# Recurrence stage: construction of the head-masked key and beta operands on Pool, with related semaphore waits on PE, Act and Pool

A Trainium2 kernel in raw Bass, reviewed for correctness before it was run.

## The reference

~~~python
import jax, jax.numpy as jnp
from jax import lax
import numpy as np
D_MODEL = 1024
BATCH = 1
SEQ = 512
DEPTH = 2
N_A = DEPTH // 2
N_B = DEPTH - N_A
D_FF = 2816
NORM_EPS = 1e-6
RW_HEAD_DIM = 64
RW_HEADS = D_MODEL // RW_HEAD_DIM
LORA_DECAY = 64
LORA_ICLR = 64
LORA_GATE = 160
RW_GN_EPS = 64e-5
NSA_HEADS = 16
NSA_GROUPS = 4
HEADS_PER_GROUP = NSA_HEADS // NSA_GROUPS
HEAD_DIM = D_MODEL // NSA_HEADS
L_CMP = 32
D_CMP = 16
L_SEL = 64
N_SEL = 16
WINDOW = 512
CMP_HIDDEN = 256
Q_BLK = 32
ROPE_THETA = 10000.0
FORCE_SCORE = 1e6
NEG_INF = -1e30
kernel_name = 'rwkv7_nsa_yoco_macaron'
def rmsnorm(x, g):
    x32 = x.astype(jnp.float32)
    y = x32 * lax.rsqrt(jnp.mean(x32 * x32, axis=-1, keepdims=True) + NORM_EPS)
    return y.astype(x.dtype) * g
def swiglu(x, w_gate, w_up, w_down):
    return (jax.nn.silu(x @ w_gate) * (x @ w_up)) @ w_down
def rope(x, pos):
    half = x.shape[-1] // 2
    inv = ROPE_THETA ** (-jnp.arange(half, dtype=jnp.float32) / half)
    ang = pos.astype(jnp.float32)[:, None] * inv[None, :]
    cos = jnp.cos(ang)[None, :, None, :].astype(x.dtype)
    sin = jnp.sin(ang)[None, :, None, :].astype(x.dtype)
    x1, x2 = x[..., :half], x[..., half:]
    return jnp.concatenate([x1 * cos - x2 * sin, x2 * cos + x1 * sin], axis=-1)
def masked_softmax(logits, mask):
    p = jax.nn.softmax(jnp.where(mask, logits.astype(jnp.float32), NEG_INF), axis=-1)
    return jnp.where(mask, p, 0.0)
def rwkv7_time_mix(x, mu, w_rkv, w0, w_lora_a, w_lora_b, a0, a_lora_a, a_lora_b,
                   g_lora_a, g_lora_b, k_k, k_a, r_k, gn_w, gn_b, w_o):
    B, S, D = x.shape
    H, N = RW_HEADS, RW_HEAD_DIM
    xx = jnp.pad(x, ((0, 0), (1, 0), (0, 0)))[:, :-1] - x
    x_r, x_w, x_k, x_v, x_a, x_g = [x + xx * mu[i] for i in range(6)]
    rkv = jnp.einsum('cbsd,cde->cbse', jnp.stack([x_r, x_k, x_v]), w_rkv)
    r, k, v = rkv[0], rkv[1], rkv[2]
    w = -jax.nn.softplus(-(w0 + jnp.tanh(x_w @ w_lora_a) @ w_lora_b)) - 0.5
    decay = jnp.exp(-jnp.exp(w.astype(jnp.float32)))
    a = jax.nn.sigmoid(a0 + (x_a @ a_lora_a) @ a_lora_b)
    g = jax.nn.sigmoid(x_g @ g_lora_a) @ g_lora_b
    kk = (k * k_k).reshape(B, S, H, N).astype(jnp.float32)
    kk = kk / jnp.maximum(jnp.sqrt(jnp.sum(kk * kk, axis=-1, keepdims=True)), 1e-12)
    k = k * (1.0 + (a - 1.0) * k_a)
    heads = lambda t: t.reshape(B, S, H, N)
    r, k, v, a, decay = heads(r), heads(k), heads(v), heads(a), heads(decay)
    def step(state, inp):
        r_t, w_t, k_t, v_t, kk_t, a_t = inp
        sa = jnp.einsum('bhij,bhj->bhi', state, -kk_t)
        state = (state * w_t[:, :, None, :]
                 + sa[..., None] * (kk_t * a_t)[:, :, None, :]
                 + v_t[..., :, None] * k_t[..., None, :])
        return state, jnp.einsum('bhij,bhj->bhi', state, r_t)
    seq_first = lambda t: jnp.moveaxis(t.astype(jnp.float32), 1, 0)
    state0 = jnp.zeros((B, H, N, N), jnp.float32)
    _, y = lax.scan(step, state0, (seq_first(r), seq_first(decay), seq_first(k),
                                    seq_first(v), seq_first(kk), seq_first(a)))
    y = jnp.moveaxis(y, 0, 1)
    mean = jnp.mean(y, axis=-1, keepdims=True)
    var = jnp.mean((y - mean) ** 2, axis=-1, keepdims=True)
    y = ((y - mean) * lax.rsqrt(var + RW_GN_EPS)).reshape(B, S, D).astype(x.dtype) * gn_w + gn_b
    bonus = jnp.sum(r * k * r_k, axis=-1, keepdims=True) * v
    y = y + bonus.reshape(B, S, D)
    return (y * g) @ w_o
def nsa_shared_kv(x, kv_norm, kv_w, kv_k_norm, cmp_pos_k, cmp_k_w1, cmp_k_w2,
                  cmp_pos_v, cmp_v_w1, cmp_v_w2):
    B, S, _ = x.shape
    G, dh = NSA_GROUPS, HEAD_DIM
    h = rmsnorm(x, kv_norm)
    kv = (h @ kv_w).reshape(B, S, 6, G, dh)
    k_cmp_tok, v_cmp_tok, k_sel, v_sel, k_win, v_win = [kv[:, :, i] for i in range(6)]
    pos = jnp.arange(S)
    k_sel = rope(rmsnorm(k_sel, kv_k_norm[1]), pos)
    k_win = rope(rmsnorm(k_win, kv_k_norm[2]), pos)
    n_cmp = (S - L_CMP) // D_CMP + 1
    idx = jnp.arange(n_cmp)[:, None] * D_CMP + jnp.arange(L_CMP)[None, :]
    def compress(tok, pos_emb, w1, w2):
        blocks = tok[:, idx] + pos_emb[:, None, :]
        blocks = jnp.moveaxis(blocks, 3, 2).reshape(B, n_cmp, G, L_CMP * dh)
        return jax.nn.gelu(blocks @ w1) @ w2
    k_cmp = rmsnorm(compress(k_cmp_tok, cmp_pos_k, cmp_k_w1, cmp_k_w2), kv_k_norm[0])
    v_cmp = compress(v_cmp_tok, cmp_pos_v, cmp_v_w1, cmp_v_w2)
    return k_cmp, v_cmp, k_sel, v_sel, k_win, v_win
def nsa_attention(h, shared, w_q, q_norm, w_o):
    k_cmp, v_cmp, k_sel, v_sel, k_win, v_win = shared
    B, S, _ = h.shape
    H, G, HPG, dh = NSA_HEADS, NSA_GROUPS, HEADS_PER_GROUP, HEAD_DIM
    qg = h @ w_q
    q = rmsnorm(qg[..., :H * dh].reshape(B, S, H, dh), q_norm)
    q_rot = rope(q, jnp.arange(S))
    gates = jax.nn.sigmoid(qg[..., H * dh:].reshape(B, S, H, 3))
    n_blk = S // Q_BLK
    nsel = S // L_SEL
    n_top = min(N_SEL, nsel)
    n_cmp = k_cmp.shape[1]
    scale = dh ** -0.5
    lpad = L_CMP // D_CMP - 1
    stride = L_SEL // D_CMP
    span = stride + lpad
    lim = stride * (nsel - 1) + 1
    rpad = stride * (nsel - 1) + span - lpad - n_cmp
    kb_sel = jnp.transpose(k_sel.reshape(B, nsel, L_SEL, G, dh), (0, 3, 1, 2, 4))
    vb_sel = jnp.transpose(v_sel.reshape(B, nsel, L_SEL, G, dh), (0, 3, 1, 2, 4))
    k_win_pad = jnp.pad(k_win, ((0, 0), (WINDOW, 0), (0, 0), (0, 0)))
    v_win_pad = jnp.pad(v_win, ((0, 0), (WINDOW, 0), (0, 0), (0, 0)))
    cmp_end = jnp.arange(n_cmp) * D_CMP + L_CMP - 1
    blk = jnp.arange(nsel)
    bi = jnp.arange(B)[:, None, None, None]
    gi = jnp.arange(G)[None, None, :, None]
    def to_blocks(t):
        return jnp.moveaxis(t.reshape(B, n_blk, Q_BLK, G, HPG, t.shape[-1]), 1, 0)
    def attend(args):
        qc, qrc, gc, ci = args
        s0 = ci * Q_BLK
        t = s0 + jnp.arange(Q_BLK)
        lc = jnp.einsum('bqghd,bngd->bqghn', qc, k_cmp) * scale
        p_cmp = masked_softmax(lc, (cmp_end[None, :] <= t[:, None])[None, :, None, None, :])
        o_cmp = jnp.einsum('bqghn,bngd->bqghd', p_cmp.astype(v_cmp.dtype), v_cmp)
        imp = jnp.pad(jnp.sum(p_cmp, axis=3), ((0, 0), (0, 0), (0, 0), (lpad, rpad)))
        p_slc = imp[..., 0:lim:stride]
        for o in range(1, span):
            p_slc = p_slc + imp[..., o:o + lim:stride]
        cur = t // L_SEL
        forced = (blk[None, :] == 0) | (blk[None, :] == cur[:, None]) | (blk[None, :] == cur[:, None] - 1)
        future = blk[None, :] * L_SEL > t[:, None]
        score = jnp.where(forced[None, :, None, :], FORCE_SCORE, p_slc)
        score = jnp.where(future[None, :, None, :], -1.0, score)
        _, sel = lax.top_k(score, n_top)
        kg = kb_sel[bi, gi, sel].reshape(B, Q_BLK, G, n_top * L_SEL, dh)
        vg = vb_sel[bi, gi, sel].reshape(B, Q_BLK, G, n_top * L_SEL, dh)
        tok = (sel[..., None] * L_SEL + jnp.arange(L_SEL)).reshape(B, Q_BLK, G, n_top * L_SEL)
        ls = jnp.einsum('bqghd,bqgkd->bqghk', qrc, kg) * scale
        p_sel = masked_softmax(ls, (tok <= t[None, :, None, None])[:, :, :, None, :])
        o_sel = jnp.einsum('bqghk,bqgkd->bqghd', p_sel.astype(vg.dtype), vg)
        kw = lax.dynamic_slice_in_dim(k_win_pad, s0, WINDOW + Q_BLK, axis=1)
        vw = lax.dynamic_slice_in_dim(v_win_pad, s0, WINDOW + Q_BLK, axis=1)
        kpos = s0 - WINDOW + jnp.arange(WINDOW + Q_BLK)
        mw = (kpos[None, :] <= t[:, None]) & (kpos[None, :] > t[:, None] - WINDOW) & (kpos[None, :] >= 0)
        lw = jnp.einsum('bqghd,bkgd->bqghk', qrc, kw) * scale
        p_win = masked_softmax(lw, mw[None, :, None, None, :])
        o_win = jnp.einsum('bqghk,bkgd->bqghd', p_win.astype(vw.dtype), vw)
        return gc[..., 0:1] * o_cmp + gc[..., 1:2] * o_sel + gc[..., 2:3] * o_win
    o = lax.map(attend, (to_blocks(q), to_blocks(q_rot), to_blocks(gates), jnp.arange(n_blk)))
    o = jnp.moveaxis(o, 0, 1).reshape(B, S, H * dh)
    return o @ w_o
def setup_inputs(seed: int = 0) -> dict:
    key = jax.random.key(seed)
    ks = iter(jax.random.split(key, 64))
    nrm = lambda shape, s: jax.random.normal(next(ks), shape, jnp.float32) * s
    uni = lambda shape, lo, hi: jax.random.uniform(next(ks), shape, jnp.float32, lo, hi)
    D, H, dh, G = D_MODEL, NSA_HEADS, HEAD_DIM, NSA_GROUPS
    return {
        'x': nrm((BATCH, SEQ, D), 1.0),
        'norm_ffn1': 1.0 + nrm((DEPTH, D), 0.02),
        'ffn1_w_gate': nrm((DEPTH, D, D_FF), D ** -0.5),
        'ffn1_w_up': nrm((DEPTH, D, D_FF), D ** -0.5),
        'ffn1_w_down': nrm((DEPTH, D_FF, D), D_FF ** -0.5),
        'norm_mix': 1.0 + nrm((DEPTH, D), 0.02),
        'norm_ffn2': 1.0 + nrm((DEPTH, D), 0.02),
        'ffn2_w_gate': nrm((DEPTH, D, D_FF), D ** -0.5),
        'ffn2_w_up': nrm((DEPTH, D, D_FF), D ** -0.5),
        'ffn2_w_down': nrm((DEPTH, D_FF, D), D_FF ** -0.5),
        'rw_mu': uni((N_A, 6, D), 0.0, 1.0),
        'rw_w_rkv': nrm((N_A, 3, D, D), D ** -0.5),
        'rw_w0': uni((N_A, D), -5.0, 1.0),
        'rw_w_lora_a': nrm((N_A, D, LORA_DECAY), D ** -0.5),
        'rw_w_lora_b': nrm((N_A, LORA_DECAY, D), 0.1 * LORA_DECAY ** -0.5),
        'rw_a0': nrm((N_A, D), 0.1),
        'rw_a_lora_a': nrm((N_A, D, LORA_ICLR), D ** -0.5),
        'rw_a_lora_b': nrm((N_A, LORA_ICLR, D), 0.5 * LORA_ICLR ** -0.5),
        'rw_g_lora_a': nrm((N_A, D, LORA_GATE), D ** -0.5),
        'rw_g_lora_b': nrm((N_A, LORA_GATE, D), LORA_GATE ** -0.5),
        'rw_k_k': 0.85 + nrm((N_A, D), 0.05),
        'rw_k_a': 1.0 + nrm((N_A, D), 0.05),
        'rw_r_k': nrm((N_A, RW_HEADS, RW_HEAD_DIM), 0.1),
        'rw_gn_w': 1.0 + nrm((N_A, D), 0.02),
        'rw_gn_b': nrm((N_A, D), 0.02),
        'rw_w_o': nrm((N_A, D, D), D ** -0.5),
        'kv_norm': 1.0 + nrm((D,), 0.02),
        'kv_w': nrm((D, 6 * G * dh), D ** -0.5),
        'kv_k_norm': 1.0 + nrm((3, dh), 0.02),
        'cmp_pos_k': nrm((L_CMP, dh), 0.5),
        'cmp_k_w1': nrm((L_CMP * dh, CMP_HIDDEN), (L_CMP * dh) ** -0.5),
        'cmp_k_w2': nrm((CMP_HIDDEN, dh), CMP_HIDDEN ** -0.5),
        'cmp_pos_v': nrm((L_CMP, dh), 0.5),
        'cmp_v_w1': nrm((L_CMP * dh, CMP_HIDDEN), (L_CMP * dh) ** -0.5),
        'cmp_v_w2': nrm((CMP_HIDDEN, dh), CMP_HIDDEN ** -0.5),
        'nsa_w_q': nrm((N_B, D, H * dh + 3 * H), D ** -0.5),
        'nsa_q_norm': 1.0 + nrm((N_B, dh), 0.02),
        'nsa_w_o': nrm((N_B, H * dh, D), (H * dh) ** -0.5),
    }
def reference(x, norm_ffn1, ffn1_w_gate, ffn1_w_up, ffn1_w_down, norm_mix, norm_ffn2,
              ffn2_w_gate, ffn2_w_up, ffn2_w_down, rw_mu, rw_w_rkv, rw_w0, rw_w_lora_a,
              rw_w_lora_b, rw_a0, rw_a_lora_a, rw_a_lora_b, rw_g_lora_a, rw_g_lora_b,
              rw_k_k, rw_k_a, rw_r_k, rw_gn_w, rw_gn_b, rw_w_o, kv_norm, kv_w, kv_k_norm,
              cmp_pos_k, cmp_k_w1, cmp_k_w2, cmp_pos_v, cmp_v_w1, cmp_v_w2,
              nsa_w_q, nsa_q_norm, nsa_w_o):
    shared = None
    for l in range(DEPTH):
        x = x + 0.5 * swiglu(rmsnorm(x, norm_ffn1[l]), ffn1_w_gate[l], ffn1_w_up[l], ffn1_w_down[l])
        h = rmsnorm(x, norm_mix[l])
        if l < N_A:
            i = l
            x = x + rwkv7_time_mix(h, rw_mu[i], rw_w_rkv[i], rw_w0[i], rw_w_lora_a[i], rw_w_lora_b[i],
                                   rw_a0[i], rw_a_lora_a[i], rw_a_lora_b[i], rw_g_lora_a[i],
                                   rw_g_lora_b[i], rw_k_k[i], rw_k_a[i], rw_r_k[i], rw_gn_w[i],
                                   rw_gn_b[i], rw_w_o[i])
        else:
            i = l - N_A
            x = x + nsa_attention(h, shared, nsa_w_q[i], nsa_q_norm[i], nsa_w_o[i])
        x = x + 0.5 * swiglu(rmsnorm(x, norm_ffn2[l]), ffn2_w_gate[l], ffn2_w_up[l], ffn2_w_down[l])
        if l == N_A - 1:
            shared = nsa_shared_kv(x, kv_norm, kv_w, kv_k_norm, cmp_pos_k, cmp_k_w1, cmp_k_w2,
                                   cmp_pos_v, cmp_v_w1, cmp_v_w2)
    return x
_drawn_inputs = setup_inputs
def setup_inputs(seed=0):
    import zlib
    import numpy as np
    out = dict(_drawn_inputs(seed))
    spreads = {}
    factors = {'norm_ffn1': 4.227,
     'norm_mix': 2.701,
     'norm_ffn2': 5.664,
     'rw_w_lora_a': 8.0,
     'rw_w_lora_b': 8.0,
     'rw_k_k': 3.475,
     'rw_gn_w': 5.846,
     'rw_gn_b': 5.019,
     'kv_norm': 8.0,
     'kv_k_norm': 8.0,
     'nsa_q_norm': 8.0,
     'cmp_pos_v': 4.232}
    for name, (base, spread) in spreads.items():
        noise = np.random.default_rng([zlib.crc32(name.encode()), seed]).standard_normal(out[name].shape)
        drawn = base * np.exp(spread * noise) if base else spread * noise
        out[name] = __import__('jax').numpy.asarray(drawn.astype(out[name].dtype))
    for name, factor in factors.items():
        out[name] = (out[name] * factor).astype(out[name].dtype)
    return out
~~~

## The kernel before

This version failed with a data race:

~~~text
RaceCondition: Serialization hazard (Pool instruction with Q7 core 0 writing SBUF partitions 64-79 then Pool instruction with Q7 core 4 writing SBUF partitions 64-79): the earlier instruction is Pool instruction #126 and engine Pool is only synchronized with Pool instructions through #124 when the current instruction issues; two Q7 cores both reading, or both writing, the same 16 SBUF partitions at the same time can corrupt data and hang the Pool engine (seen on trn2 hardware). Make the Pool engine wait for the earlier instruction's completion before it issues the current one.
Earlier instruction:
I-6338 :  PL Memset out=[dt.float32@kz0_rec_set+32768:[[512, 64], [1, 512]]] mode=Const constant=0 
Current instruction:
I-6344 :  PL TensorScalarPtr out=[dt.float32@kk0_rec_set:[[512, 128], [1, 512]]] in=[dt.float32@k_rec_set:[[512, 128], [1, 512]], dt.float32@cur0_rec_set+2:[[8, 128], [1, 1]]] op0=AluOpType.mult reverse0=False op1=AluOpType.bypass reverse1=False apply_transpose=False is_tensor_scalar_addr=False is_scalar_tensor_tensor=False is_tensor_tensor_scan=False negate_second_output=False  update:S[pk_rec]++1
~~~

Parts that the change does not touch are left out, as marked.

~~~python
from contextlib import ExitStack
import numpy as np
import concourse.bass as bass
from concourse import mybir
ALU = mybir.AluOpType
ACT = mybir.ActivationFunctionType
AX = mybir.AxisListType
F32 = mybir.dt.float32
F32R = mybir.dt.float32r
P = 128
T = 512
D = 1024
ND = D // P
F = 2816
NF = F // P
KMAX = 8
SLOTS = 4
EPS = 1e-6
GN_EPS = 64e-5
def fp(view):
    return view.bitcast(F32)
VECTORS = ["norm_ffn1", "norm_mix", "norm_ffn2", "kv_norm", "rw_mu", "rw_w0", "rw_a0", "rw_k_k", "rw_k_a",
           "rw_r_k", "rw_gn_w", "rw_gn_b"]
class Core:
    def __init__(self, nc, ctx, ins, consts):
        self.nc, self.ins, self.consts = nc, ins, consts
        sb = lambda name, shape, dt=F32: ctx.enter_context(nc.sbuf_tensor(name, shape, dt))
# ... lines 28 to 46 left out
def open_stage(core, ctx, tag, names):
    nc = core.nc
    s = {n: nc.alloc_semaphore(f"{n}_{tag}") for n in names}
    sb = lambda name, shape, dt=F32: ctx.enter_context(nc.sbuf_tensor(f"{name}_{tag}", shape, dt))
    ps = lambda name, shape: ctx.enter_context(nc.psum_tensor(f"{name}_{tag}", shape, F32))
    return s, sb, ps
def close_stage(core, s):
# ... lines 54 to 59 left out
    for sem in s.values():
        nc.release_semaphore(sem)
# ... lines 62 to 85 left out
FFN_SEMS = ["raw0", "raw1", "raw2", "raw3", "w_free", "w_hi", "w_ready", "rstd", "h_lo", "h_hi", "h32", "sq",
# ... lines 87 to 228 left out
PASSES = [("r", 0, ND), ("lw", 1, 1), ("k", 2, ND), ("la", 4, 1), ("v", 3, ND), ("lg", 5, 2)]
MAIN = ("r", "k", "v")
MIX_SEMS = ["raw0", "raw1", "raw2", "raw3", "w_free", "w_hi", "w_ready", "rstd", "h", "sq", "sq_used", "ms",
            "dx", "mix32", "mix_hi", "mix_lo", "out", "st0", "st1", "st2", "st3", "ready", "pad"]
def mix_project(core, tag, rkv, lora):
# ... lines 234 to 246 left out
    with ExitStack() as ctx:
# ... lines 248 to 280 left out
        def _(dve):
            dve.sem_inc(s["w_ready"], SLOTS)
            dve.sem_inc(s["ready"], 1)
            nc.vector.memset(h[:, :, 0:1], 0.0).then_inc(s["pad"], 1)
            dve.wait_ge(s["ms"], 1)
            nc.vector.reciprocal(rstd[:], ms[:]).then_inc(s["rstd"], 1)
# ... lines 287 to 291 left out
            dve.wait_ge(s["h"], ND)
            dve.wait_ge(s["pad"], 1)
            def mix_tile(name, m, slot, d):
                mu = core.vec("rw_mu", mu_row[name])
# ... lines 296 to 315 left out
        def _(act):
# ... lines 317 to 324 left out
            def round_tile(name, m, slot, d):
                act.wait_ge(s["mix32"], m + 1)
                act.wait_ge(s["ready"], 1)
                dst = mhi[:, buf[name], d] if isinstance(d, int) else flat(mhi[:, buf[name], one(d)])
                nc.scalar.activation(dst, mix32[:, slot], ACT.Copy).then_inc(s["mix_hi"], 1)
            for d in range(ND):
                round_tile("r", d, d % 4, d)
            for name, _, n in PASSES:
                def step(unit, slot, rounds, e, j):
# ... lines 334 to 337 left out
                    if name in MAIN:
# ... lines 339 to 343 left out
                        dst = rkv[MAIN.index(name)].rearrange("(e p) t -> e p t", p=P)[one(e)].rearrange("a p t -> p (a t)")
                        act.dma_start(dst, staged[:, turn]).then_inc(s[f"st{turn}"], 16)
                    else:
                        m = widths[name][j]
# ... lines 348 to 353 left out
        def _(pool):
# ... lines 355 to 357 left out
            def low_tile(name, m, slot, d):
# ... lines 359 to 362 left out
                else:
                    dst, hi = flat(mlo[:, buf[name], one(d)]), flat(fp(mhi[:, buf[name], one(d)]))
                nc.gpsimd.tensor_tensor(dst, mix32[:, slot], hi, ALU.subtract).then_inc(s["mix_lo"], 1)
            for d in range(ND):
                low_tile("r", d, d % 4, d)
# ... lines 368 to 393 left out
PAIR_EVENTS = {
# ... lines 395 to 402 left out
PARTS, FINISH_PARTS = 6, 3
C = 64
NC_ = T // C
NT = T // P
KAPPA = float(np.exp(-0.5))
LEVELS = (2, 4, 8, 16, 32)
LN_SCALE = 2.0 ** 16
W0H, A0H, KK, HKA, OKA, RK, GNW, GNB = range(8)
def recurrence(core, tag, rkv, lora, yhi, ylo):
    nc, ins = core.nc, core.ins
    with ExitStack() as ctx:
        s, sb, ps = open_stage(core, ctx, tag, list(PAIR_EVENTS) + ["ready", "consts", "pv"])
        def at(eng, p, name, k):
            eng.wait_ge(s[name], p * PAIR_EVENTS[name] + k)
        def plain(eng):
            eng.sem_inc(s["ready"], 1)
        def steps(eng, prepare, step, finish):
# ... lines 420 to 443 left out
        ctr, qs, q = sb("ctr", [P, NC_]), sb("qs", [P, NC_]), slots("q", [P, NC_])
        eex, ep, em = row("eex"), row("ep"), row("em")
        sqk, kk0, kf, kp, a1 = (row(n) for n in ("sqk", "kk0", "kf", "kp", "a1"))
        inv = sqk
        kk, beta = kk0, a1
        rk, bon, gsb = row("rk"), slots("bon", [P, T]), slots("gsb", [P, T])
        ar = slots("ar", [P, NT, 2, P])
        bt, kt = row("bt"), row("kt")
        bz = [sb(f"bz{h}", [P, T]) for h in range(2)]
        kz = [sb(f"kz{h}", [P, T]) for h in range(2)]
        vtok, btok, ktok = (slots(n, [P, NT, P]) for n in ("vtok", "btok", "ktok"))
        aw = slots("aw", [P, NT, 2, P])
        bl = [sb(f"bl{h}", [P, NT, 2, P]) for h in range(2)]
        kl = [sb(f"kl{h}", [P, NT, 2, P]) for h in range(2)]
# ... lines 458 to 469 left out
        def _(sp):
            for dst, name in ((masks, "c_masks"), (merge, "c_merge"), (first_level, "c_first")):
                sp.dma_start(dst[:], core.consts[name]).then_inc(s["consts"], 16)
            sp.dma_start(i64[:], core.consts["c_i64"]).then_inc(s["consts"], 16)
            def load(p, first):
                if not first:
                    at(sp, p - 1, "bon", 1)
                    at(sp, p - 1, "tilde", 4)
                    at(sp, p - 1, "pk", 4)
                    at(sp, p - 1, "sqk", 1)
                for c, dst in enumerate((r, k, v)):
                    src = rkv[c].rearrange("(e p) t -> e p t", p=P)[one(p)].rearrange("a p t -> p (a t)")
                    sp.dma_start(dst[:], src).then_inc(s["loaded"], 16)
                if not first:
                    at(sp, p - 1, "gsb", 1)
                cols = bass.ds(p * P, P)
                for dst, src in ((wb[:], ins["rw_w_lora_b"][0][:, cols]), (ab[:], ins["rw_a_lora_b"][0][:, cols]),
                                 (gb[:, 0], ins["rw_g_lora_b"][0][0:P, cols]),
                                 (gb[0:32, 1], ins["rw_g_lora_b"][0][P:P + 32, cols])):
                    sp.dma_start(dst, src).then_inc(s["lora_w"], 16)
            load(0, True)
            with sp.Fori(0, ND - 1) as i:
                load(i + 1, False)
        @block.tensor
        def _(pe):
            pe.wait_ge(s["consts"], 64)
            def prepare(p, slot, part):
                if part == 0:
                    at(pe, p, "lora_w", 64)
                    if not isinstance(p, int):
                        at(pe, p - 1, "nm", 2)
                        at(pe, p - 1, "aw", 1)
                    elif p:
                        pe.wait_ge(s["nm"], 2 * p)
                        pe.wait_ge(s["aw"], p)
                    nc.tensor.matmul(bank[:, 4], wb[:], lora["lw"][0:C, 0], start=True, stop=True).then_inc(s["zp"], 1)
                    nc.tensor.matmul(bank[:, 5], ab[:], lora["la"][0:C, 0], start=True, stop=True).then_inc(s["ap"], 1)
                if part == 1:
                    at(pe, p, "sqk", 1)
                    at(pe, p, "tw", 1)
                    nc.tensor.matmul(bank[:, 4], core.head_ones[:], sqk[:], start=True, stop=True).then_inc(s["ssk"], 1)
                    at(pe, p, "ta", 1)
                    nc.tensor.matmul(bank[:, 5], gb[:, 0], lora["lg"][:, 0], start=True, stop=False)
                    nc.tensor.matmul(bank[:, 5], gb[0:32, 1], lora["lg"][0:32, 1], start=False, stop=True).then_inc(s["gp"], 1)
                if part == 2:
                    at(pe, p, "loaded", 48)
                    at(pe, p, "clip", 1)
                    for t in range(NT):
                        mm = nc.tensor.transpose(bank[:, 4, t * P:(t + 1) * P], v[:, t * P:(t + 1) * P], core.ident[:])
                    mm.then_inc(s["vturn"], 1)
                if part == 3:
                    at(pe, p, "rk", 1)
                    at(pe, p, "gsb", 1)
                    nc.tensor.matmul(bank[:, 5], core.head_ones[:], rk[:], start=True, stop=True).then_inc(s["bsum"], 1)
                if part >= 4:
                    for n, src in ((0, ar[slot][:, :, 0]), (1, tiles(bt[:])), (2, tiles(kt[:]))):
                        if (n == 2) != (part == 5):
                            continue
                        at(pe, p, "tilde", 4)
                        at(pe, p, *(("vtok", 1), ("bon", 1), ("tok", 1))[n])
                        for t in range(NT):
                            mm = nc.tensor.transpose(bank[:, 4 + n % 2, t * P:(t + 1) * P], src[:, t], core.ident[:])
                        mm.then_inc(s["turn"], 1)
            def finish(p, slot, part):
                if part == 0:
                    at(pe, p, "ysb", 1)
                    nc.tensor.matmul(bank[:, 6], core.head_ones[:], ysb[:], start=True, stop=True).then_inc(s["mean"], 1)
                if part == 1:
                    at(pe, p, "sqy", 1)
                    nc.tensor.matmul(bank[:, 6], core.head_ones[:], sqy[:], start=True, stop=True).then_inc(s["var"], 1)
            def step(p, slot, first, last):
                A, V_, B_, K_ = ar[slot], vtok[slot], btok[slot], ktok[slot]
                at(pe, p, "tilde", 4)
                at(pe, p, "pad", 4)
                at(pe, p, "tok", 3)
                for h in range(2):
                    for n, rhs in enumerate((bz, kz)):
                        if h == 1:
                            at(pe, p, "bl" if n == 0 else "kl", 2)
# ... lines 549 to 552 left out
                        mm.then_inc(s["score"], 1)
                        if n == 0 and not first:
                            finish(p - 1, 1 - slot, h)
                    for t in range(NT):
# ... lines 557 to 565 left out
                for level in range(len(LEVELS)):
                    over = level == len(LEVELS) - 1
                    for h in range(2):
                        if level == 0:
                            at(pe, p, "x_init", 3 * h + 3)
                            at(pe, p, "nm", h + 1)
                            at(pe, p, "bl", 4)
                            if h == 0 and not first:
                                at(pe, p - 1, "lny", 1)
                        else:
# ... lines 576 to 578 left out
                        mm.then_inc(s["g_mm"], 1)
                    if not last:
                        prepare(p + 1, 1 - slot, level)
                    for h in range(2):
                        at(pe, p, "g", 2 * level + h + 1)
                        for t in range(NT):
                            cs = slice(t * P, (t + 1) * P)
                            mm = nc.tensor.matmul(bank[:, 2 * h + 1, cs], g[h][:, t], xt[h][:, t], start=True, stop=True)
                            if not over:
                                mm = nc.tensor.matmul(bank[:, 2 * h, cs], xt[h][:, t], g[h][:, t], start=True, stop=True)
                        mm.then_inc(s["x_mm"], 1)
                if not last:
                    prepare(p + 1, 1 - slot, PARTS - 1)
                at(pe, p, "aw", 1)
                for h in range(2):
                    at(pe, p, "x", 8 + h + 1)
                    for t in range(NT):
                        mm = nc.tensor.matmul(bank[:, 6 + h, t * P:(t + 1) * P], xt[h][:, t], aw[slot][:, t, h], start=True, stop=True)
                    mm.then_inc(s["au_mm"], 1)
                for h in range(2):
                    at(pe, p, "au", h + 1)
                    for t in range(NT):
                        mm = nc.tensor.matmul(bank[C * h:C * h + C, 0, t * P:(t + 1) * P], au[h][:, t, 0:C], bl[h][:, t, 1],
                                              start=True, stop=True)
                mm.then_inc(s["rp_mm"], 1)
                for h in range(2):
                    for c in range(NC_):
                        cp = slice(C * (c % 2), C * (c % 2) + C)
                        mm = nc.tensor.matmul(bank[C * h:C * h + C, 1 + 2 * (c % 2), c * C:(c + 1) * C], au[h][cp, c // 2, 0:C],
                                              B_[cp, c // 2, C * h:C * h + C], start=True, stop=True)
                mm.then_inc(s["f_mm"], 1)
                if not last:
                    at(pe, p + 1, "tok", 3)
                for h in range(2):
                    hc = slice(C * h, C * h + C)
                    for c in range(NC_):
                        cp = slice(C * (c % 2), C * (c % 2) + C)
                        out = bank[hc, 2 + 2 * (c % 2), c * C:(c + 1) * C]
                        nc.tensor.matmul(out, B_[cp, c // 2, hc], au[h][cp, c // 2, C:P], start=True, stop=False)
                        mm = nc.tensor.matmul(out, K_[cp, c // 2, hc], V_[cp, c // 2, hc], start=False, stop=True)
                mm.then_inc(s["z_mm"], 1)
                def chain(c):
                    at(pe, p, "f", 2)
                    if c == 1:
                        at(pe, p, "z", 2)
                    else:
                        at(pe, p, "state", c - 1)
                    plain(pe)
                    for h in range(2):
                        hp = slice(C * h, C * h + C)
                        state = zq[hp, 0] if c == 1 else st[hp, c]
                        mm = nc.tensor.matmul(bank[hp, 4, c * C:(c + 1) * C], ft[hp, c], state, start=True, stop=True)
                    mm.then_inc(s["chain"], 1)
                def outputs(t):
                    at(pe, p, "rp", 1)
                    if t:
                        at(pe, p, "state", 2 * t)
                    for h in range(2):
                        hp = slice(C * h, C * h + C)
                        out = bank[hp, 5, t * P:(t + 1) * P]
                        nc.tensor.matmul(out, V_[:, t, hp], kl[h][:, t, 1], start=True, stop=False)
                        nc.tensor.matmul(out, au[h][:, t, C:P], bl[h][:, t, 1], start=False, stop=False)
                        for c in (2 * t, 2 * t + 1):
                            if c:
                                state = zq[hp, 0] if c == 1 else st[hp, c]
                                mm = nc.tensor.matmul(bank[hp, 5, c * C:(c + 1) * C], state, rp[hp, c * C:(c + 1) * C],
                                                      start=False, stop=(c % 2 == 1))
                    return mm
# ... lines 647 to 655 left out
        def _(act):
            A = nc.scalar.activation
            def prepare(p, slot, part):
# ... lines 659 to 670 left out
                    at(act, p, "clip", 1)
                    A(inv[:], sqk[:], ACT.Ln, scale=LN_SCALE).then_inc(s["lnk"], 1)
                    at(act, p, "lnk", 1)
                    A(inv[:], inv[:], ACT.Exp, scale=-0.5, bias=half_log[:, 0:1]).then_inc(s["inv"], 1)
                if part == 2:
                    at(act, p, "ce", 1)
                    A(eex[:], ce[:], ACT.Exp, scale=-KAPPA).then_inc(s["eex"], 1)
                    A(ep[:], cc[:], ACT.Exp, scale=-KAPPA).then_inc(s["ep"], 1)
                    A(em[:], cc[:], ACT.Exp, scale=KAPPA).then_inc(s["em"], 1)
                    at(act, p, "qsum", 1)
                    A(q[slot][:], qs[:], ACT.Exp, scale=-KAPPA).then_inc(s["q"], 1)
                    at(act, p, "vturn", 1)
                    A(vtok[slot][:].rearrange("p t c -> p (t c)"), bank[:, 4], ACT.Copy).then_inc(s["vtok"], 1)
                if part == 4:
                    at(act, p, "turn", 1)
                    A(aw[slot][:, :, :, 0:C], bank[:, 4].rearrange("p (t h c) -> p t h c", t=NT, h=2), ACT.Copy).then_inc(s["tok"], 1)
                    at(act, p, "turn", 2)
                    A(btok[slot][:].rearrange("p t c -> p (t c)"), bank[:, 5], ACT.Copy).then_inc(s["tok"], 1)
                if part == 5:
                    at(act, p, "turn", 3)
                    A(ktok[slot][:].rearrange("p t c -> p (t c)"), bank[:, 4], ACT.Copy).then_inc(s["tok"], 1)
            def finish(p, slot, part):
                if part == 0:
                    at(act, p, "y_mm", 1)
                    A(ysb[:], bank[:, 5], ACT.Copy).then_inc(s["ysb"], 1)
                    at(act, p, "dev", 1)
                    A(sqy[:], dev[:], ACT.Square).then_inc(s["sqy"], 1)
                if part == 1:
                    at(act, p, "var", 1)
                    A(rs[:], bank[:, 6], ACT.Ln, scale=1.0 / C, bias=core.eps[:, 1:2]).then_inc(s["lny"], 1)
                    at(act, p, "lny", 1)
                    A(rs[:], rs[:], ACT.Exp, scale=-0.5).then_inc(s["rs"], 1)
                if part == 2:
                    at(act, p, "yn", 3)
                    plain(act)
                    A(flat(yhi[:, one(p)]), yn[:], ACT.Copy).then_inc(s["yhi"], 1)
            def step(p, slot, first, last):
                if not first:
                    finish(p - 1, 1 - slot, 0)
                    finish(p - 1, 1 - slot, 1)
                at(act, p, "lakv", 1)
                A(aw[slot][:, :, :, C:P], bank[:, 5].rearrange("p (t h c) -> p t h c", t=NT, h=2), ACT.Copy).then_inc(s["aw"], 1)
                for part in range(PARTS):
                    if part == 1 and not first:
                        finish(p - 1, 1 - slot, 2)
                    if not last:
                        prepare(p + 1, 1 - slot, part)
                for h in range(2):
                    at(act, p, "au_mm", h + 1)
                    A(au[h][:].rearrange("p t c -> p (t c)"), bank[:, 6 + h], ACT.Copy).then_inc(s["au"], 1)
            steps(act, prepare, step, finish)
        @block.gpsimd
        def _(pool):
            G = nc.gpsimd
            eye = core.ident[:].rearrange("p (a c) -> p a c", a=1).to_broadcast([P, NT, P])
            for n in range(2):
                for t in (bz, kz):
                    other = slice(C * (1 - n), C * (1 - n) + C)
                    G.memset(t[n][other], 0.0)
            def prepare(p, slot, part):
                c = cur[slot]
                if part == 0:
                    at(pool, p, "cur", 1)
                    at(pool, p, "loaded", 48)
                    plain(pool)
                    G.tensor_scalar(kk0[:], k[:], c[:, KK:KK + 1], None, ALU.mult).then_inc(s["pk"], 1)
                    at(pool, p, "ta", 1)
                    plain(pool)
                    G.tensor_scalar(kf[:], ta[:], c[:, HKA:HKA + 1], c[:, OKA:OKA + 1], ALU.mult, ALU.add).then_inc(s["pk"], 1)
                    G.tensor_scalar(a1[:], ta[:], 0.5, 0.5, ALU.mult, ALU.add).then_inc(s["pk"], 1)
                    at(pool, p, "pk", 2)
                    G.tensor_tensor(kp[:], k[:], kf[:], ALU.mult).then_inc(s["pk"], 1)
                if part == 1:
                    at(pool, p, "pk", 3)
                    at(pool, p, "inv", 1)
                    G.tensor_tensor(kk[:], kk0[:], inv[:], ALU.mult).then_inc(s["pk"], 1)
                    at(pool, p, "pk", 5)
                    G.tensor_tensor(beta[:], kk[:], a1[:], ALU.mult).then_inc(s["pk"], 1)
                if part == 2:
                    at(pool, p, "em", 1)
                    at(pool, p, "pk", 6)
                    for h in range(2):
                        hp = slice(C * h, C * h + C)
                        G.tensor_tensor(kz[h][hp], kp[hp], em[hp], ALU.mult).then_inc(s["pad"], 1)
                        G.tensor_tensor(bz[h][hp], beta[hp], em[hp], ALU.mult).then_inc(s["pad"], 1)
            def finish(p, slot, part):
                if part == 2:
                    at(pool, p, "yhi", 1)
                    plain(pool)
                    G.tensor_tensor(flat(ylo[:, one(p)]), yn[:], flat(fp(yhi[:, one(p)])), ALU.subtract).then_inc(s["pair"], 1)
            def step(p, slot, first, last):
                for h in range(2):
                    m = first_level[:, 1:2].to_broadcast([P, NT, P])
                    at(pool, p, "bl", 2 * h + 2)
                    G.tensor_tensor(xt[h][:], bl[h][:, :, 0], m, ALU.mult).then_inc(s["x_init"], 1)
                    at(pool, p, "x_init", 3 * h + 1)
                    G.tensor_tensor(xt[h][:], xt[h][:], eye, ALU.add).then_inc(s["x_init"], 1)
                    at(pool, p, "nm", h + 1)
                    G.tensor_tensor(x[h][:], x[h][:], eye, ALU.add).then_inc(s["x_init"], 1)
                for part in range(PARTS):
                    if not last:
                        prepare(p + 1, 1 - slot, part)
                    if part == 0 and not first:
                        finish(p - 1, 1 - slot, 2)
            steps(pool, prepare, step, finish)
            pool.wait_ge(s["pair"], ND)
        @block.vector
        def _(dve):
            V = nc.vector
            TT = V.tensor_tensor
            V.memset(half_log[:], 0.5 * float(np.log(LN_SCALE)))
            V.memset(resets[:], 1.0).then_inc(s["pv"], 1)
            dve.wait_ge(s["pv"], 1)
            V.memset(resets[:].rearrange("p (c t) -> p c t", t=C)[:, :, 0:1], 0.0)
            for c, name, a in ((W0H, "rw_w0", 0.5), (A0H, "rw_a0", 0.5), (KK, "rw_k_k", 1.0), (HKA, "rw_k_a", 0.5),
                               (RK, "rw_r_k", 1.0), (GNW, "rw_gn_w", 1.0), (GNB, "rw_gn_b", 1.0)):
                V.tensor_scalar(pv[:, :, c], core.vec(name), a, None, ALU.mult)
            V.tensor_scalar(pv[:, :, OKA], core.vec("rw_k_a"), -0.5, 1.0, ALU.mult, ALU.add).then_inc(s["pv"], 1)
            dve.wait_ge(s["pv"], 2)
            dve.wait_ge(s["consts"], 64)
            by_chunk = lambda view: view.rearrange("p (c t) -> p c t", t=C)
            spread = lambda view: view.rearrange("p (c a) -> p c a", a=1).to_broadcast([P, NC_, C])
            two_masks = masks[:].rearrange("p a c -> p (a c)").rearrange("p (o n) -> p o n", o=1).to_broadcast([P, 2, 2 * P])
            def prepare(p, slot, part):
                c = cur[slot]
                if part == 0:
                    plain(dve)
                    V.tensor_copy(c[:], pv[:, one(p)].rearrange("p a c -> p (a c)")).then_inc(s["cur"], 1)
                if part == 1:
                    at(dve, p, "tw", 1)
                    V.tensor_scalar(sg[:], tw[:], 0.5, 0.5, ALU.mult, ALU.add).then_inc(s["sg"], 1)
                    at(dve, p, "ssk", 1)
                    V.tensor_scalar(sqk[:], bank[:, 4], 1e-24, None, ALU.max).then_inc(s["clip"], 1)
                    at(dve, p, "sg", 1)
                    V.tensor_tensor_scan(cum[:], resets[:], sg[:], 0.0, ALU.mult, ALU.add).then_inc(s["cum"], 1)
                    at(dve, p, "cum", 1)
                    V.tensor_scalar(ctr[:], by_chunk(cum[:])[:, :, C - 1], 0.5, None, ALU.mult).then_inc(s["ctr"], 1)
                if part == 2:
                    at(dve, p, "ctr", 1)
# ... lines 810 to 814 left out
                    at(dve, p, "loaded", 48)
                    at(dve, p, "pk", 4)
                    V.scalar_tensor_tensor(out=rk[:], in0=r[:], scalar=c[:, RK:RK + 1], in1=kp[:], op0=ALU.mult,
                                           op1=ALU.mult).then_inc(s["rk"], 1)
                if part == 3:
                    at(dve, p, "ep", 1)
                    at(dve, p, "eex", 1)
                    at(dve, p, "pk", 6)
                    V.scalar_tensor_tensor(out=ar[slot][:, :, 0], in0=tiles(kk[:]), scalar=-1.0, in1=tiles(eex[:]), op0=ALU.mult,
                                           op1=ALU.mult).then_inc(s["tilde"], 1)
                    TT(ar[slot][:, :, 1], tiles(r[:]), tiles(ep[:]), ALU.mult).then_inc(s["tilde"], 1)
                    at(dve, p, "em", 1)
                    TT(kt[:], kp[:], em[:], ALU.mult).then_inc(s["tilde"], 1)
                    TT(bt[:], beta[:], em[:], ALU.mult).then_inc(s["tilde"], 1)
                if part == 4:
                    at(dve, p, "bsum", 1)
# ... lines 831 to 846 left out
            def step(p, slot, first, last):
                for h in range(2):
# ... lines 849 to 855 left out
                    at(dve, p, "score", 3 * h + 3)
                    TT(x[h][:], tiles(bank[:, 4 if h == 0 else 7]), first_level[:, 0:1].to_broadcast([P, NT, P]), ALU.mult).then_inc(s["nm"], 1)
                for level in range(len(LEVELS)):
                    over = level == len(LEVELS) - 1
# ... lines 860 to 888 left out
PROJECT_SEMS = ["raw0", "raw1", "raw2", "raw3", "w_free", "w_hi", "w_ready", "rstd", "h_lo", "h_hi", "h32", "sq",
                "sq_used", "ms", "out", "st0", "st1", "ready"]
def project(core, tag, gain, weights, dst):
    nc = core.nc
    cols = weights.shape[1]
# ... lines 894 to 985 left out
ADD_SEMS = ["raw0", "raw1", "raw2", "raw3", "w_free", "w_hi", "w_ready", "out", "added", "ready"]
# ... lines 987 to 1035 left out
G = 4
KIND = G * C
N_CMP = (T - 32) // 16 + 1
CMP_LEN, CMP_STRIDE, CMP_HIDDEN = 32, 16, 256
NL = CMP_LEN // 2
NH = CMP_HIDDEN // P
ROTATE_EVENTS = {"sqx": 1, "ss": 1, "ln": 1, "rs": 1, "n": 1, "perm": 1, "t1": 1, "t2": 1, "rot": 1}
def rotate(core, tag, source, tiles, gain_of, plain_out, rot_out, scale=1.0):
    nc = core.nc
    per = tiles // len(gain_of)
    with ExitStack() as ctx:
# ... lines 1047 to 1066 left out
        def _(sp):
# ... lines 1068 to 1073 left out
            for dst, name in ((cos[:], "c_cos"), (sin[:], "c_sin"), (swap[:], "c_swap")):
                sp.dma_start(dst, core.consts[name]).then_inc(s["consts"], 16)
            with loop(sp) as i:
                for j in range(2):
# ... lines 1078 to 1105 left out
        def _(pe):
            with loop(pe) as i:
                for j in range(2):
                    m = 2 * i + j
                    at(pe, m, "sqx")
                    at(pe, m, "ln")
                    nc.tensor.matmul(p_ss[:, j], core.head_ones[:], sq[:, j], start=True, stop=True).then_inc(s["ss"], 1)
            pe.wait_ge(s["consts"], 48)
            with loop(pe) as i:
# ... lines 1115 to 1119 left out
        def _(dve):
            dve.wait_ge(s["gains"], 32 * len(gain_of))
            nc.vector.tensor_scalar(gain[:], gain[:], scale, None, ALU.mult).then_inc(s["scaled"], 1)
            dve.wait_ge(s["scaled"], 1)
            dve.wait_ge(s["consts"], 48)
# ... lines 1125 to 1152 left out
def values(core, tag, kv, v_tok, k_cmp, v_cmp):
    nc, ins = core.nc, core.ins
    with ExitStack() as ctx:
# ... lines 1156 to 1164 left out
        NB = G * N_CMP
# ... lines 1166 to 1175 left out
        def _(sp):
            for which in range(2):
                src = kv[which * KIND:(which + 1) * KIND].rearrange("(g d) t -> d g t", d=C)
                sp.dma_start(tok[0:C, which], src).then_inc(s["tok"], 16)
                sp.dma_start(tok[C:P, which, :, 0:T - 1], src[:, :, 1:T]).then_inc(s["tok"], 16)
                p_src = ins["cmp_pos_k" if which == 0 else "cmp_pos_v"].rearrange("(l a) d -> l (a d)", a=2)
                sp.dma_start(pos_rows[:, which], p_src).then_inc(s["pos"], 16)
# ... lines 1183 to 1246 left out
        def _(dve):
# ... lines 1248 to 1251 left out
            for n, (which, lp) in enumerate(steps):
# ... lines 1253 to 1255 left out
                nc.vector.tensor_scalar(blk[:, n % 4].rearrange("p (g n) -> p g n", g=G), src,
                                        pos[:, which, lp:lp + 1], None, ALU.add).then_inc(s["blk"], 1)
            dve.wait_ge(s["gain"], 16)
            dve.wait_ge(s["rsc"], 1)
# ... lines 1260 to 1274 left out
STEPS = attention_steps()
ATTENTION_EVENTS = {
# ... lines 1277 to 1280 left out
N_LOADS = 9
def attention(core, tag, q_plain, q_rot, gate_logits, k_rot, v_tok, k_cmp, v_cmp, yhi, ylo):
    nc, ins = core.nc, core.ins
    U = len(STEPS)
    assert U % 4 == 0
    per_body = {e: sum(st[0] in kinds for st in STEPS) for e, kinds in ATTENTION_EVENTS.items()}
    with ExitStack() as ctx:
# ... lines 1288 to 1317 left out
        def _(sp):
            sp.dma_start(glog[:], gate_logits).then_inc(s["gl"], 16)
            for dst, name in ((causal, "c_causal"), (cmp_neg, "c_cmp_neg"), (has_block, "c_has_block")):
                sp.dma_start(dst[:], core.consts[name]).then_inc(s["consts"], 16)
            with sp.Fori(0, 2) as i:
                for g in range(2):
# ... lines 1324 to 1331 left out
                    for q, dst in ((q_plain, qp[g]), (q_rot, qr[g])):
                        src = q.rearrange("(e x j p) t -> x e p j t", x=2, j=2, p=P)[g][one(i)].rearrange("o p j t -> (o p) j t")
                        sp.dma_start(dst[:], src).then_inc(s[f"in{g}"], 16)
                    for b in range(2):
                        src = v_tok.rearrange("(b e) p (t x d) -> b x e p t d", b=2, x=2, d=C)[b][g][one(i)].rearrange("o p t d -> (o p) t d")
                        sp.dma_start(vv[g][:, b], src).then_inc(s[f"in{g}"], 16)
                    src = v_cmp.rearrange("(e x n) d -> x e n d", x=2, n=N_CMP)[g][one(i)].rearrange("o n d -> (o n) d")
                    sp.dma_start(vc[g][:], src).then_inc(s[f"in{g}"], 16)
        @block.tensor
        def _(pe):
# ... lines 1342 to 1418 left out
        def _(act):
            A = nc.scalar.activation
# ... lines 1421 to 1440 left out
            def copy(i, u):
# ... lines 1442 to 1444 left out
                if kind == "turn":
                    act.sem_inc(s["ready"], 1)
                    A(flat(yhi[:, one(4 * i + (2 * g + pair))]), bank[:, 4], ACT.Copy).then_inc(s["copied_a"], 1)
                elif kind == "cmp":
                    A(pt[0:N_CMP, u % 2, 0], bank[0:N_CMP, 4], ACT.Copy).then_inc(s["copied_a"], 1)
# ... lines 1450 to 1459 left out
        def _(dve):
            V = nc.vector
# ... lines 1462 to 1466 left out
            dve.wait_ge(s["gates"], 1)
            V.tensor_scalar(gates[:, 0, 0::3], gates[:, 0, 0::3], has_block[:, 0:1], None, ALU.mult).then_inc(s["gates"], 1)
            dve.wait_ge(s["gates"], 2)
            credit(dve, "masked", "nmax", "copied_v", "recip", "coef", "o_sel", "o")
# ... lines 1471 to 1535 left out
def setup(core):
    nc, ins = core.nc, core.ins
    with ExitStack() as ctx:
# ... lines 1539 to 1546 left out
        def _(sp):
            sp.dma_start(core.ident[:], core.consts["c_ident"]).then_inc(s["const"], 16)
            sp.dma_start(core.head_ones[:], core.consts["c_head_ones"]).then_inc(s["const"], 16)
            for name in VECTORS:
                n = int(np.prod(ins[name].shape)) // P
# ... lines 1552 to 1557 left out
                for tile in range(2):
                    lo, hi = max(r, tile * P), min(r + n, tile * P + P)
                    if lo < hi:
                        sp.dma_start(rows[lo - tile * P:hi - tile * P, tile], src[lo - r:hi - r]).then_inc(s["rows"], 16)
            core.row_loads = sum(1 + (core.row[v] < P < core.row[v] + int(np.prod(ins[v].shape)) // P) for v in VECTORS)
        @block.scalar
# ... lines 1564 to 1593 left out
def finish(core, out):
    nc = core.nc
    with ExitStack() as ctx:
# ... lines 1597 to 1617 left out
        def _(sp):
            dst = out.rearrange("b (t p) d -> t p (b d)", p=P)
            for t in range(nt):
                sp.wait_ge(s["copied"], 2 * t + 2)
                sp.dma_start(dst[t], tok[:, t]).then_inc(s["out"], 16)
            sp.wait_ge(s["out"], 16 * nt)
def shared_kv(core, kv, k_rot, v_tok, k_cmp, v_cmp):
# ... lines 1625 to 1630 left out
def queries_attend(core, shared, yhi, ylo):
    nc, ins = core.nc, core.ins
    scratch = lambda name, rows: nc.dram_tensor(name, (rows, T), F32).ap()
# ... lines 1634 to 1638 left out
def program(nc, ins, consts, out):
    with ExitStack() as ctx:
        core = Core(nc, ctx, ins, consts)
        scratch = lambda name, *shape: nc.dram_tensor(name, shape, F32).ap()
# ... lines 1643 to 1647 left out
        with ExitStack() as mixing:
            hold = lambda name, shape, dt=F32: mixing.enter_context(nc.sbuf_tensor(name, shape, dt))
# ... lines 1650 to 1660 left out
        with ExitStack() as mixing:
            hold = lambda name, shape, dt=F32: mixing.enter_context(nc.sbuf_tensor(name, shape, dt))
# ... lines 1663 to 1667 left out
def constants():
# ... lines 1669 to 1686 left out
    tables["c_cos"] = np.tile(np.cos(angle), (4, 1))
    tables["c_sin"] = np.tile(np.concatenate([-np.sin(angle), np.sin(angle)]), (2, 1))
    tables["c_swap"] = (a // C == b // C) & ((a - b) % C == half)
    return {n: np.ascontiguousarray(t).astype(np.float32) for n, t in tables.items()}
_INS = ['x', 'norm_ffn1', 'ffn1_w_gate', 'ffn1_w_up', 'ffn1_w_down', 'norm_mix', 'norm_ffn2', 'ffn2_w_gate',
# ... lines 1692 to 1695 left out
def kernel(**inputs):
# ... lines 1697 to 1701 left out
    aps = {n[3:-5]: nc.dram_tensor(n, a.shape, mybir.dt.from_np(a.dtype), kind="ExternalInput").ap()
           for n, a in arrays.items()}
    out = nc.dram_tensor("out_0_dram", (1, T, D), F32, kind="ExternalOutput").ap()
# ... lines 1705 to 1708 left out
~~~

## The change

The per-head zero-padded operands `bz` and `kz` were built from memsets of one half of the partitions and products on the other half, so Pool instructions began at different partitions. They are now made by multiplying the finished rows `bt` and `kt` by a column of `core.head_ones`, so each Pool instruction here covers all 128 partitions from partition 0. The Act engine also waits on a pre-credited `pair` semaphore before it starts the output normalisation of the next head pair. The PE guard in `prepare` is put in one form, and a plain sequencer instruction separates the `tok` wait from the z matmuls.

~~~diff
--- before.py
+++ after.py
@@ -495,14 +495,11 @@
             pe.wait_ge(s["consts"], 64)
             def prepare(p, slot, part):
                 if part == 0:
                     at(pe, p, "lora_w", 64)
-                    if not isinstance(p, int):
+                    if not (isinstance(p, int) and p == 0):
                         at(pe, p - 1, "nm", 2)
                         at(pe, p - 1, "aw", 1)
-                    elif p:
-                        pe.wait_ge(s["nm"], 2 * p)
-                        pe.wait_ge(s["aw"], p)
                     nc.tensor.matmul(bank[:, 4], wb[:], lora["lw"][0:C, 0], start=True, stop=True).then_inc(s["zp"], 1)
                     nc.tensor.matmul(bank[:, 5], ab[:], lora["la"][0:C, 0], start=True, stop=True).then_inc(s["ap"], 1)
                 if part == 1:
                     at(pe, p, "sqk", 1)
@@ -608,8 +605,9 @@
                                               B_[cp, c // 2, C * h:C * h + C], start=True, stop=True)
                 mm.then_inc(s["f_mm"], 1)
                 if not last:
                     at(pe, p + 1, "tok", 3)
+                    plain(pe)
                 for h in range(2):
                     hc = slice(C * h, C * h + C)
                     for c in range(NC_):
                         cp = slice(C * (c % 2), C * (c % 2) + C)
@@ -691,8 +689,9 @@
                     A(ktok[slot][:].rearrange("p t c -> p (t c)"), bank[:, 4], ACT.Copy).then_inc(s["tok"], 1)
             def finish(p, slot, part):
                 if part == 0:
                     at(act, p, "y_mm", 1)
+                    at(act, p, "pair", 1)
                     A(ysb[:], bank[:, 5], ACT.Copy).then_inc(s["ysb"], 1)
                     at(act, p, "dev", 1)
                     A(sqy[:], dev[:], ACT.Square).then_inc(s["sqy"], 1)
                 if part == 1:
@@ -721,13 +720,10 @@
             steps(act, prepare, step, finish)
         @block.gpsimd
         def _(pool):
             G = nc.gpsimd
+            pool.sem_inc(s["pair"], 1)
             eye = core.ident[:].rearrange("p (a c) -> p a c", a=1).to_broadcast([P, NT, P])
-            for n in range(2):
-                for t in (bz, kz):
-                    other = slice(C * (1 - n), C * (1 - n) + C)
-                    G.memset(t[n][other], 0.0)
             def prepare(p, slot, part):
                 c = cur[slot]
                 if part == 0:
                     at(pool, p, "cur", 1)
@@ -745,15 +741,14 @@
                     at(pool, p, "inv", 1)
                     G.tensor_tensor(kk[:], kk0[:], inv[:], ALU.mult).then_inc(s["pk"], 1)
                     at(pool, p, "pk", 5)
                     G.tensor_tensor(beta[:], kk[:], a1[:], ALU.mult).then_inc(s["pk"], 1)
-                if part == 2:
-                    at(pool, p, "em", 1)
-                    at(pool, p, "pk", 6)
-                    for h in range(2):
-                        hp = slice(C * h, C * h + C)
-                        G.tensor_tensor(kz[h][hp], kp[hp], em[hp], ALU.mult).then_inc(s["pad"], 1)
-                        G.tensor_tensor(bz[h][hp], beta[hp], em[hp], ALU.mult).then_inc(s["pad"], 1)
+                if part == 3:
+                    at(pool, p, "tilde", 4)
+                    plain(pool)
+                    for src, dst in ((bt, bz), (kt, kz)):
+                        for h in range(2):
+                            G.tensor_scalar(dst[h][:], src[:], core.head_ones[:, C * h:C * h + 1], None, ALU.mult).then_inc(s["pad"], 1)
             def finish(p, slot, part):
                 if part == 2:
                     at(pool, p, "yhi", 1)
                     plain(pool)
@@ -772,9 +767,9 @@
                         prepare(p + 1, 1 - slot, part)
                     if part == 0 and not first:
                         finish(p - 1, 1 - slot, 2)
             steps(pool, prepare, step, finish)
-            pool.wait_ge(s["pair"], ND)
+            pool.wait_ge(s["pair"], ND + 1)
         @block.vector
         def _(dve):
             V = nc.vector
             TT = V.tensor_tensor
~~~

## The check

The check is the build for the chip, then a run in the instruction-level simulator with its race detector on. The run must end, and the outputs must be finite and agree with the reference within bounds. The ways it can end:

A. it passes
B. a data race: two accesses to the same memory (SBUF, PSUM or DRAM) that nothing orders, a PSUM bank conflict among them
C. a semaphore race: a wait that different increments can meet, or an increment or clear that is not ordered with a wait and can change what the wait sees
D. deadlock or hang: instructions wait on each other for ever, whether the build finds the cycle, the simulator stops, or the run times out
E. NaN or inf turns up in an output or on the way
F. wrong values: finite, but they differ from the reference by more than the check allows
G. a read of memory that was never written or still holds another tile's data, or an access out of bounds
H. the build refuses the kernel: no space, an operand or instruction that the hardware rules do not allow, or a check of the builder such as low-precision accumulation
I. the chip stops the program with an error

## The review, before the run

**The reported hazard.** The old memset began at partition 64, so Q7 core 0 wrote partitions that core 4 writes in a 128-partition instruction. Every visible Pool instruction in `recurrence` now starts at partition 0 and spans 128: `kk0`, `kf`, `a1`, `kp`, `kk`, `beta`, the four masked products, `xt`, `x` and `ylo`. Each core stays on its own 16 partitions, so the reported pairing cannot recur here.

**Masked values.** Column `C * h` of `core.head_ones` must be 1 on head h and 0 elsewhere. Its use as the matmul operand for head sums, with `scale=1.0 / C` applied later, supports that. It is loaded by an HWDGE DMA from an fp32 constant, so the pointer scalar is fp32. Both halves are written, so no memset is needed. The exponent is at most about 0.607·32 = 19.4, so `em` stays near 3e8 and zero times it is zero.

**`bt`, `kt`.**
- DVE writes them as `tilde` 3 and 4; Pool waits `at(pool, p, "tilde", 4)`, which covers both.
- DVE rewrites them for p+1 after `at(dve, p, "pk", 6)`, whose Pool instruction follows the pair-p masked products in Pool order.
- PE's transposes only read, and PE issues `ssk` of p+1, which leads to that `pk` 6, after them. Safe.

**`bz`, `kz`.**
- PE waits `at(pe, p, "pad", 4)`, and there are 2 × 2 = 4 increments per pair, as before.
- To overwrite them for p+1, Pool needs `tilde` 4 of p+1. That follows `pk` 6, `inv`, `clip` and `ssk`, and PE issues `ssk` after the scores of step p. The write after read is closed.

**Old readers removed.** Pool no longer reads `em` and `kp` in part 2. The remaining DVE reads precede `cur` of the next pair, which Pool awaits before writing `kp`, `kk0` and `a1`.

**Deadlock.** Pool part 3 waits on DVE part 3, which needs Pool parts 0 and 1 and Act part 2. All are earlier work. Nothing visible that leads to `tilde` needs `pad` of the same pair. Pool has no later duty in the step that others need first.

**`pair`.**
- The credit gives 1, and each finish adds 1.
- Act's finish for p waits p + 1, so Pool must have finished p − 1. For p = 0 the credit suffices.
- Pool performs finish(p − 1) in step(p), or in the final drain when p − 1 is the last pair, and what it needs from Act, `yhi` of p − 1, Act issues before its wait in finish(p), so there is no cycle.
- The closing wait `ND + 1` equals 1 + 8 = 9.
- This protects `yn` at the last pair, where no further `pk` chain orders DVE after Pool's read.
- All increments come from Pool in order, as with the `w_ready` credits in `mix_project`.

**PE guard.** For integer p > 0, `at(pe, p - 1, "nm", 2)` is the old `2 * p` if `nm` counts 2 per pair; `aw` is likewise p. p = 0 skips both. No change in meaning.

**PSUM.**
- z uses banks 2 and 4 by `c % 2`, f uses 1 and 3, rp uses 0, and outputs use 5. Within f and within z, odd and even row tiles therefore never share a bank.
- The z write to bank 4 follows `tok` 3 of p+1, after Act has drained `ktok`.
- `chain` rewrites bank 4 after `z` 2, then after each `state`.
- Scores of the next pair follow the `rp`, `f` and `z` waits.
- Bank 5 is read by Act before `lakv` rewrites it, through the `ysb` wait in PE's finish. The PSUM page of the Trainium skill requires that separation by bank and quadrant.

**DMA.** `load` waits `bon`, `tilde`, `pk` 4 and `sqk` before replacing r, k and v, and `gsb` before the LoRA weights. The counts 48 and 64 match three and four transfers.

**Least trust.** The old run stopped at the first recurrence product, so everything after it is unproven in this form. The weakest part is the undisplayed DVE body of `step` and `finish`. The reads of `cur`, `bon` and `gsb` for pair p − 1 must precede `prepare(p + 1, 1 - slot)`, which reuses those slots. DVE part 4 must also run before the level-4 x copies, since PE awaits `bon` before `x_mm`. Act's placement of finish part 2 before prepare part 1 respects the slot reuse, which suggests the same care on DVE.

Chances: A 0.48, B 0.19, C 0.03, D 0.07, E 0.03, F 0.13, G 0.03, H 0.03, I 0.01.

Forecast: A.

## The result

The version passed the check.

## Why

**The reported hazard.** The earlier run decides this part. Its report pairs a memset of `kz0_rec_set+32768` with a 128-partition product. With rows of 512, that offset is partition 64, and core 0 of the memset wrote partitions 64-79, which core 4 writes in the product. Pool was synchronised only through #124, while the memset was #126.

After the change the printed Pool code of `recurrence` has no instruction that starts at partition 64. The operands come from `G.tensor_scalar(dst[h][:], src[:], core.head_ones[:, C * h:C * h + 1], None, ALU.mult)`, which covers 128 partitions from partition 0. Each core therefore returns to its own 16 partitions, and the reported pairing has nowhere to arise in that code.

Deleting only the memsets would not have been enough. The old products wrote `kz[h][hp]` and `bz[h][hp]`, so the other halves would never have been written. A score matmul over all partitions would then read bytes that this stage never wrote. The old products for h = 1 also began at partition 64, so they would still have needed ordering against 128-partition neighbours (not run).

**Values.** Columns 0 and 64 of `head_ones` must be 1 on one head and 0 on the other. Its use as the head-sum operand implies this, and the passed comparison agrees. A product needs a finite source, since 0 times inf is NaN. The zero halves of the memset form did not depend on that.

**Overwriting `bz` and `kz`.** Pool waits `at(pool, p, "tilde", 4)`, and DVE raises `tilde` four times per pair: two for `ar`, then `kt` and `bt`. For pair p+1 that wait rests on `pk` 6, `inv`, `clip` and `ssk`. PE issues `ssk` in `prepare(p + 1, 1 - slot, level)`, after the scores of p. Two sources times two heads give 4, which meets `at(pe, p, "pad", 4)`.

**Overwriting `bt` and `kt`.** PE passes `pad` 4 of p before it issues `ssk` of p+1. The same chain then leads to DVE's wait for `pk` 6 before it writes the rows again. Pool's reads are thus ordered by semaphores.

**`pair`.** `pool.sem_inc(s["pair"], 1)` gives one credit and each finish adds one. Act's wait for pair p asks for p + 1, which means the finish of p − 1 has completed. Pool's finish of p needs `yhi` of p, which Act issues after that wait, so no later increment can meet the wait instead.

In Act's code the wait in finish part 0 stands before the `yhi` copy in part 2. Pool's finish waits for `yhi` and then raises `pair`. Without the credit, Act at p = 0 would wait for Pool while Pool waited for Act's later instruction. Had the last wait stayed at `ND`, it would have been met by 1 + 7, with the last `ylo` possibly unfinished. `ND + 1` is 1 + 8.

**The PE guard.** `at(pe, p - 1, "nm", 2)` equals the old `2 * p` if `nm` counts 2 per pair. The table entry is left out above.

**Not settled.** No run drops one edit at a time. Whether the `pair` wait, the guard or the added `plain(pe)` was needed to pass is open, and so is the purpose of `plain(pe)`. The DVE halves of `step` and `finish` are largely left out, so the reuse of `cur`, `bon` and `gsb` rests on the race detector's silence.

## On a chip

The tool message says that such a Pool overlap can corrupt data and hang the engine, as seen on trn2 hardware. The printed Pool code of `recurrence` now avoids it, but no chip run is shown. The Trainium skill's page "ScalarE: Activation LUTs" measures `Exp` on trn2, for inputs in [1,2), as off by up to 165 ULP. Nothing shown says whether the simulator models that error, so the numeric margin on a chip is open.

## The review in hindsight

The forecast was right. The deciding step was "Every visible Pool instruction in `recurrence` now starts at partition 0 and spans 128", joined to the chain through `ssk` that closes the overwrite of `bz` and `kz`. The count of `pair` as 1 + 8 = 9 against `ND + 1` closed the likeliest slip in the new credit.

One argument was right but left a step unsaid. For `bt` and `kt` the review relied on `pk` 6, "whose Pool instruction follows the pair-p masked products in Pool order". The Trainium skill's "GPSIMD Engine Reference" says that consecutive Pool instructions are not a barrier between the cores. The step holds because each core runs its own share in order and `pk` 6 completes only when all cores have finished. A semaphore path was also printed: `pad` 4, then PE's `ssk`, `clip`, `inv` and `pk`. That path does not lean on Pool order.

The review did not discuss `plain(pe)`, and the evidence still does not say what it is for.

## What to carry to other kernels

When a Pool instruction starts at a partition other than 0, list its neighbours that start elsewhere and have no completion wait between them, since the same partitions can then fall to different Q7 cores. Full 128-partition instructions with a mask column remove that case among themselves, though not against a neighbour that still starts elsewhere; every partition must then be written and the masked source must be finite. When a semaphore gains a starting credit, recount every wait on it, the closing one included.
